# A change to a kernel

A Trainium2 kernel in Tile. Each change is traced through the code before it is run; then its result is given, and at the end why.

## The inputs

From the reference program:

~~~python
D_MODEL = 1024
BATCH = 1
SEQ = 512
DEPTH = 1
CTX_LEN = 256
GRID_W = 64
D_FOURIER = D_MODEL // 2
FOURIER_GROUPS = 4
FOURIER_GROUP_DIM = D_FOURIER // FOURIER_GROUPS
D_REC = D_MODEL - D_FOURIER
REC_HEADS = 4
REC_HEAD_DIM = D_REC // REC_HEADS
CHUNK = 64
SUB_CHUNK = 16
N_EXPERTS = 16
EC_CAPACITY_FACTOR = 2
D_EXPERT = 2816
NORM_EPS = 1e-6
D_IN = D_FOURIER + 5 * D_REC
N_ADA = 6
kernel_name = "hybrid_fnet_hgrn2_ec_moe_dit"
_drawn_inputs = setup_inputs
def setup_inputs(seed: int = 0) -> dict:
    key = jax.random.key(seed)
    ks = jax.random.split(key, 20)
    nrm = lambda k, shape, s: jax.random.normal(k, shape, jnp.float32) * s
    D = D_MODEL
    return {
        "x": nrm(ks[0], (BATCH, SEQ, D), 1.0),
        "c": nrm(ks[1], (BATCH, D), 1.0),
        "ctx": nrm(ks[2], (BATCH, CTX_LEN, D), 1.0),
        "c_ctx": nrm(ks[3], (D,), 1.0),
        "w_ada": nrm(ks[4], (DEPTH, D, N_ADA * D), 0.5 * D ** -0.5),
        "b_ada": nrm(ks[5], (DEPTH, N_ADA * D), 0.01),
        "g_mix": 1.0 + nrm(ks[6], (DEPTH, D), 0.02),
        "w_in": nrm(ks[7], (DEPTH, D, D_IN), D ** -0.5),
        "w_fourier": nrm(ks[8], (DEPTH, FOURIER_GROUPS, FOURIER_GROUP_DIM, FOURIER_GROUP_DIM), FOURIER_GROUP_DIM ** -0.5),
        "lb_logits": nrm(ks[9], (DEPTH + 1, 2, D_REC), 0.5),
        "g_rec": 1.0 + nrm(ks[10], (DEPTH, D_REC), 0.02),
        "w_out": nrm(ks[11], (DEPTH, D, D), D ** -0.5),
        "g_ffn": 1.0 + nrm(ks[12], (DEPTH, D), 0.02),
        "w_router": nrm(ks[13], (DEPTH, D, N_EXPERTS), D ** -0.5),
        "w_exp_gate": nrm(ks[14], (DEPTH, N_EXPERTS, D, D_EXPERT), D ** -0.5),
        "w_exp_up": nrm(ks[15], (DEPTH, N_EXPERTS, D, D_EXPERT), D ** -0.5),
        "w_exp_down": nrm(ks[16], (DEPTH, N_EXPERTS, D_EXPERT, D), D_EXPERT ** -0.5),
        "g_final": 1.0 + nrm(ks[17], (D,), 0.02),
    }
def setup_inputs(seed=0):
    import zlib
    import numpy as np
    out = dict(_drawn_inputs(seed))
    spreads = {}
    factors = {'ctx': 8.0,
     'c_ctx': 8.0,
     'b_ada': 5.599,
     'g_mix': 8.0,
     'lb_logits': 8.0,
     'g_rec': 8.0,
     'g_ffn': 8.0,
     'g_final': 2.871}
    for name, (base, spread) in spreads.items():
        noise = np.random.default_rng([zlib.crc32(name.encode()), seed]).standard_normal(out[name].shape)
        drawn = base * np.exp(spread * noise) if base else spread * noise
        out[name] = __import__('jax').numpy.asarray(drawn.astype(out[name].dtype))
    for name, factor in factors.items():
        out[name] = (out[name] * factor).astype(out[name].dtype)
    return out
~~~

## The kernel

This version passes the check below. Parts that the changes do not touch are left out, as marked.

~~~python
from contextlib import ExitStack
import numpy as np
import concourse.bass as bass
from concourse import mybir
from concourse._compat import with_exitstack
from concourse.masks import make_identity
F32 = mybir.dt.float32
F32R = mybir.dt.float32r
BF16 = mybir.dt.bfloat16
I32 = mybir.dt.int32
AF = mybir.ActivationFunctionType
ALU = mybir.AluOpType
AX = mybir.AxisListType
PSUM = bass.MemoryType.PSUM
P = 128
S = 512
CT = 256
D = 1024
NK = D // P
NH = 4
NE = 16
CAP = 64
DE = 2816
HALF = DE // 2
EPS = 1e-6
NROW = HALF // P
NSLOT_L = 7
NSLOT_R = 6
ADA_AT = (1, 4)
ADA_END = 5
TURN_AT = (6, 7)
WARM = (44, 0, 4, 0, 0)
TURN = 3.0
TURN1 = 1.3
INIT_AT = 4
CTXF = 3
C_COND = 0
C_BADA = 16
C_GMIX = 64
C_GFFN = 72
C_GREC = 80
C_GFIN = 84
C_VEC = 92
C_WR = 0
C_WF = 128
C_LB = 640
C_MAT = 656
K_CC = 0
K_SC = 128
K_MASK = 256
K_IOTA = 448
K_TRI = 512
K_ALL = 640
NPOS = S // 2 + 1
NEV = S // 4 + 1
def raw(ap, offset, dims):
    return bass.AP(ap.tensor, ap.offset + offset, [list(ap.ap[0])] + [list(d) for d in dims])
@with_exitstack
def hybrid_kernel(ctx: ExitStack, tc, x, ctxt, small, const, pos, w_ada, b_ada, w_in, w_out,
                  wg, wu, wd, out):
    nc = tc.nc
    nv, ns, ng, nt = nc.vector, nc.scalar, nc.gpsimd, nc.tensor
    ALL = slice(None)
    EN = mybir.EngineType
    front = ExitStack()
    ps = ctx.enter_context(tc.tile_pool(name="ps", bufs=1, space=PSUM))
    NB = {"acc": 4, "c": 2, "m": 1, "z": 1}
    def bank(tag, name):
        return ps.tile([P, 512], F32, tag=tag, bufs=NB[tag], name=name)
    pz = ctx.enter_context(tc.tile_pool(name="pz", bufs=1, side="left"))
    pk = tc.alloc_tile_pool(name="pk", bufs=1, side="left")
    p1b = tc.alloc_tile_pool(name="p1b", bufs=1, side="left")
    wst = tc.alloc_tile_pool(name="wst", bufs=1, side="right")
    hl = tc.alloc_tile_pool(name="hl", bufs=1, side="right")
    pc = tc.alloc_tile_pool(name="pc", bufs=1, side="left")
    sm = hl.tile([P, C_VEC], F32, name="sm")
    ns.dma_start(sm, small[:, :C_VEC])
    smm = hl.tile([P, C_MAT], F32, name="smm")
    cst = hl.tile([P, K_ALL], F32, name="cst")
    ident = pz.tile([P, P], F32, name="ident")
    make_identity(nc, ident)
    ones = pz.tile([P, 32], F32, name="ones")
    ng.memset(ones, 1.0)
    mhalf = pz.tile([P, 8], F32, name="mhalf")
    ng.memset(mhalf, -0.5)
    gt2b = pz.tile([P, 512], F32, name="gt2b")
    mask = cst[:, K_MASK:K_MASK + 192].rearrange("p (l t) -> p l t", l=6).bitcast(I32)
    one = ones[:, 0:1]
    def rms_scale(r_out, ss, n, width):
        nv.tensor_scalar(r_out, ss, 1.0 / width, EPS, op0=ALU.mult, op1=ALU.add)
        ng.tensor_tensor(r_out, r_out, mhalf[:, :n], op=ALU.pow)
    xlat = pk.tile([P, 4, D], F32, tag="rows", name="xlat")
    xctx = p1b.tile([P, 2, D], F32, tag="u", name="xctx")
    RB, SB = 4, 4
    def raw_tile(name):
        return wst.tile([P, 2, 512], F32, tag="raw", bufs=RB, name=name)
    def load_seg(col, kk, name):
        w = raw_tile(name)
        nc.sync.dma_start(w, w_in[kk * 256:(kk + 1) * 256, col:col + 512]
                          .rearrange("(a p) f -> p a f", p=P))
        return w
    def split_tile(w, name, low=None):
        wh = wst.tile([P, 2, 512], F32R, tag="wh", bufs=SB, name=f"{name}h")
        wl = wst.tile([P, 2, 512], F32R, tag="wl", bufs=SB, name=f"{name}l")
        ns.copy(wh, w)
        (low or nv).tensor_tensor(wl, w, wh.bitcast(F32), op=ALU.subtract)
        return wh, wl
    def mm3(o, a, b, start, stop):
        nt.matmul(o, lhsT=a[0], rhs=b[0], start=start, stop=False)
        nt.matmul(o, lhsT=a[1], rhs=b[0], start=False, stop=False)
        nt.matmul(o, lhsT=a[0], rhs=b[1], start=False, stop=stop)
    def pick(pair, sl):
        return (pair[0][sl], pair[1][sl])
    for i in range(4):
        nc.sync.dma_start(xlat[:, i, :], x[i * P:(i + 1) * P])
    cs = hl.tile([P, NK, 32], F32, name="cs")
    ng.memset(cs, 0.0)
    cond = sm[:, C_COND:C_COND + 16].rearrange("p (k r) -> p k r", r=2)
    csig = pz.tile([P, NK, 2], F32, name="csig")
    ns.activation(csig, cond, AF.Sigmoid)
    nv.tensor_tensor(cs[:, :, :2], cond, csig, op=ALU.mult)
    bada = sm[:, C_BADA:C_BADA + 48]
    def ada_mm(acc, k, j, w, n):
        nt.matmul(acc[32 * j:32 * j + 32, :n], lhsT=cs[:, k, :], rhs=w,
                  start=(k == 0), stop=(k == NK - 1), tile_position=(0, 32 * j))
    a1 = pz.tile([P, 2, NK], F32, name="a1")
    sh1 = pz.tile([P, 2, NK], F32, name="sh1")
    class AdaFirst:
        def __init__(self, n):
            self.n = n
            if n % 2 == 0:
                w = p1b.tile([P, 2, 4, 256], F32, tag="v", name=f"adaw{n}_v")
                self.w = [w[:, 0], w[:, 1]] + [pc.tile([P, 4, 256], F32, tag=f"fctx{d}", name=f"adaw{n}_{d}")
                                               for d in range(2)]
            else:
                self.w = [wst.tile([P, 4, 256], F32, tag="wh" if t % 2 else "wl", bufs=SB, name=f"adaw{n}_{t}")
                          for t in range(4)]
            for t, w in enumerate(self.w):
                k4, a = divmod(t, 2)
                c0 = a * D + n * 256
                nc.sync.dma_start(w, w_ada[k4 * 512:(k4 + 1) * 512, c0:c0 + 256].rearrange("(b p) d -> p b d", p=P))
        def part(self, t):
            if t == 0:
                self.acc = bank("m" if self.n == 0 else "z", f"adaA{self.n}")
            for b in range(4):
                for j in range(4):
                    ada_mm(self.acc, 4 * t + b, j, self.w[2 * t + j // 2][:, b, (j % 2) * P:(j % 2 + 1) * P], P)
        def finish(self):
            n = self.n
            hs = slice(2 * n, 2 * n + 2)
            row = pc.tile([P, P], F32, tag="gcc", bufs=2, name=f"adar{n}")
            nv.tensor_copy(row, self.acc[:, :P])
            tp = bank("m", f"adaT{n}")
            nt.transpose(tp[:, :P], row, ident)
            src = raw(tp[:], 0, [[1, 2], [32, 4]])
            t = pc.tile([P, 2, 2], F32, tag="adat", bufs=2, name=f"adat{n}")
            nv.tensor_tensor(t, src[:, :, 2:4], bada[:, 8 + 2 * n:10 + 2 * n][:, None].to_broadcast([P, 2, 2]),
                             op=ALU.add)
            nv.scalar_tensor_tensor(a1[:, :, hs], t, 1.0,
                                    sm[:, C_GMIX:C_GMIX + 8][:, None, hs].to_broadcast([P, 2, 2]),
                                    op0=ALU.add, op1=ALU.mult)
            nv.tensor_tensor(sh1[:, :, hs], src[:, :, 0:2], bada[:, hs][:, None].to_broadcast([P, 2, 2]),
                             op=ALU.add)
    fq = p1b.tile([P, NH, 3, S], F32, tag="fq", name="xT_")
    xT = fq.rearrange("p h a s -> p (h a s)").rearrange("p (k n) -> p k n", n=S + CT)
    ssq = pz.tile([P, 6], F32, name="ssq")
    rr = pz.tile([P, 6], F32, name="rr")
    def norm_rows(i, rows):
        junk = p1b.tile([P, D], F32, tag="gg", name=f"junk{i}")
        ns.activation(junk, rows, AF.Square, accum_out=ssq[:, i:i + 1])
        rms_scale(rr[:, i:i + 1], ssq[:, i:i + 1], 1, D)
        nv.tensor_scalar(rows, rows, rr[:, i:i + 1], None, op0=ALU.mult)
    def turn_lat(tp, k, i):
        nt.transpose(tp[:, i * P:(i + 1) * P], xlat[:, i, k * P:(k + 1) * P], ident)
    def evict_lat(tp, k):
        (ns.copy if k % 2 else nv.tensor_copy)(xT[:, k, :S], tp)
    def turn_ctx(k):
        tp = bank("c", f"xTc{k}")
        for a in range(2):
            for i in range(2):
                nt.transpose(tp[:, (2 * a + i) * P:(2 * a + i + 1) * P],
                             xctx[:, i, (k + a) * P:(k + a + 1) * P], ident)
        (ns.copy if k % 4 else nv.tensor_copy)(xT[:, k:k + 2, S:], tp.rearrange("p (a n) -> p a n", a=2))
    hlA = hl.tile([P, 2, 4, S], F32R, name="hlA")
    hl2 = tc.alloc_tile_pool(name="hl2", bufs=1, side="right")
    hlB = hl2.tile([P, 2, 4, S], F32R, name="hlB")
    def lat(k, sl=ALL):
        t = hlB if k < 4 else hlA
        return (t[:, 0, k % 4, sl], t[:, 1, k % 4, sl])
    hctx = (pc.tile([P, NK, CT], F32R, name="hctx_h"), pc.tile([P, NK, CT], F32R, name="hctx_l"))
    mods = pc.tile([P, 4, S], F32, tag="adaacc", name="mods")
    def modulate(k, r, between=None):
        src = xT[:, k, :S] if r == 0 else xT[:, k, S:]
        hi, lo = lat(k) if r == 0 else pick(hctx, (ALL, k))
        ns.activation(hi, src, AF.Identity, bias=sh1[:, r, k:k + 1], scale=a1[:, r, k:k + 1])
        m = mods[:, k % 4, :S if r == 0 else CT]
        nv.tensor_scalar(m, src, a1[:, r, k:k + 1], sh1[:, r, k:k + 1], op0=ALU.mult, op1=ALU.add)
        if between:
            between()
        nv.tensor_tensor(lo, m, hi.bitcast(F32), op=ALU.subtract)
    class Segment:
        def __init__(self, name, col, rows, with_ctx, low=None):
            self.name, self.col, self.rows, self.with_ctx = name, col, rows, with_ctx
            self.al, self.low = None, low
            self.loaded = {}
            self.parts = {}
            self.ahead, self.follow = False, None
        def split(self, kk, a, high=None, low=None):
            if kk not in self.loaded:
                self.load(kk)
            if a == 0:
                self.parts[kk] = [wst.tile([P, 2, 512], F32R, tag=t, bufs=SB, name=f"{self.name}{kk}{t}")
                                  for t in ("wh", "wl")]
            w, (wh, wl) = self.loaded[kk], self.parts[kk]
            (high or ns.copy)(wh[:, a], w[:, a])
            if low:
                low.tensor_tensor(wl[:, a], w[:, a], wh[:, a].bitcast(F32), op=ALU.subtract)
                return
            ng.tensor_tensor(wl[:, a], w[:, a], wh[:, a].bitcast(F32), op=ALU.subtract)
        def load(self, kk):
            self.loaded[kk] = load_seg(self.col, kk, f"{self.name}{kk}r")
        def units(self, kk):
            if self.al is None:
                self.al = [bank("acc", f"{self.name}_l{i}") for i in range(4)]
                self.ac = [bank("c", f"{self.name}_c{i}") for i in range(2)] if self.with_ctx else []
            if kk in self.parts:
                w2 = self.parts.pop(kk)
            else:
                if kk not in self.loaded:
                    self.load(kk)
                w2 = split_tile(self.loaded.pop(kk), f"{self.name}{kk}", self.low)
            for a in range(2):
                k = 2 * kk + a
                if self.ahead and kk + 1 < 4:
                    self.split(kk + 1, a)
                elif self.ahead and self.follow:
                    self.follow.split(0, a)
                st, sp = k == 0, k == NK - 1
                w = pick(w2, (ALL, a))
                for i in range(4):
                    cb = slice(i * P, (i + 1) * P)
                    if self.rows:
                        mm3(self.al[i], lat(k, cb), w, st, sp)
                    else:
                        mm3(self.al[i], pick(w, (ALL, cb)), lat(k), st, sp)
                    yield
                if self.with_ctx and self.rows:
                    for i in range(2):
                        mm3(self.ac[i], pick(hctx, (ALL, k, slice(i * P, (i + 1) * P))), w, st, sp)
                        yield
                elif self.with_ctx:
                    for i in range(4):
                        cb = slice(i * P, (i + 1) * P)
                        mm3(self.ac[i // 2][:, (i % 2) * CT:(i % 2 + 1) * CT],
                            pick(w, (ALL, cb)), pick(hctx, (ALL, k)),
                            st and i % 2 == 0, sp and i % 2 == 1)
                        if i % 2:
                            yield
        def step(self, kk):
            for _ in self.units(kk):
                pass
    class AdaGroup:
        def __init__(self, g):
            self.g, self.acc = g, None
        def step(self, k):
            g = self.g
            if self.acc is None:
                self.acc = pc.tile([P, 2, D], F32, tag="adaacc", name=f"adaacc{g}")
            w = (adabuf[0][:, 0:2], adabuf[0][:, 2:4], adabuf[1])[k % 3]
            nc.sync.dma_start(w, w_ada[k * P:(k + 1) * P, g * 2048:(g + 1) * 2048]
                              .rearrange("p (a d) -> p a d", a=2))
            for a in range(2):
                if k == 0:
                    nv.tensor_scalar(self.acc[:, a], w[:, a], cs[:, k, :1], None, op0=ALU.mult)
                else:
                    nv.scalar_tensor_tensor(self.acc[:, a], w[:, a], cs[:, k, :1], self.acc[:, a],
                                            op0=ALU.mult, op1=ALU.add)
        def finish(self):
            g = self.g
            brow = pc.tile([P, 512], F32, tag="gcc", bufs=2, name=f"brow{g}")
            ng.memset(brow, 0.0)
            for j in range(4):
                c0 = g * 2048 + j * 512
                ng.dma_start(brow[32 * j:32 * j + 1, :], b_ada[:, c0:c0 + 512])
            row = pc.tile([P, 512], F32, tag="gcc", bufs=2, name=f"adag{g}")
            acc = bank("z", f"ada{g}")
            for j in range(4):
                nt.matmul(acc[32 * j:32 * j + 32], lhsT=ones, rhs=self.acc[:, j // 2, (j % 2) * 512:(j % 2 + 1) * 512],
                          start=True, stop=True, tile_position=(0, 32 * j))
            nv.tensor_tensor(row, acc, brow, op=ALU.add)
            tp = bank("m", f"adagT{g}")
            for i in range(4):
                nt.transpose(tp[:, i * P:(i + 1) * P], row[:, i * P:(i + 1) * P], ident)
            return row, raw(tp[:], 0, [[32, 4], [P, 4]])
    sq = Segment("q", 512, False, False)
    sff = Segment("ff", 1536, False, True)
    sfb = Segment("fb", 2048, False, True)
    sv = Segment("v", 1024, True, True)
    sg = Segment("g", 2560, False, False, ng)
    su = Segment("u", 0, False, False, ng)
    opening = ExitStack()
    opening.enter_context(tc.manual_schedule(engines={EN.PE, EN.DVE, EN.Activation, EN.Pool, EN.SP}))
    idle = bank("z", "idle")
    def active(n):
        for _ in range(n):
            nt.transpose(idle[:, :P], ident, ident)
    active(WARM[0])
    ada = AdaFirst(0)
    for kk in range(2):
        sq.load(kk)
    tps = [bank("acc", f"xTp{k}") for k in range(4)]
    for i in range(4):
        norm_rows(i, xlat[:, i, :])
        for k in range(4):
            turn_lat(tps[k], k, i)
        active(WARM[1 + i])
        if i == 2:
            ada.part(0)
    for k in range(4):
        evict_lat(tps[k], k)
    ada.part(1)
    ada.finish()
    turned = {}
    for n in range(4):
        for k in (2 * n, 2 * n + 1):
            if n == 0:
                modulate(k, 0, lambda: sq.split(0, k, nv.tensor_copy, nv if k == 0 else ng))
            else:
                modulate(k, 0)
        for k in turned:
            evict_lat(turned[k], k)
        turned = {}
        if n < 3:
            ada = AdaFirst(n + 1)
            if n < 2:
                sq.load(n + 2)
        if n == 2:
            for i in range(2):
                nc.sync.dma_start(xctx[:, i, :], ctxt[i * P:(i + 1) * P])
            nc.sync.dma_start(smm, small[:, C_VEC:])
            nc.sync.dma_start(cst, const)
        for m, _ in enumerate(sq.units(n)):
            if n < 3 and m < 2:
                sq.split(n + 1, m)
            if n < 3 and m in ADA_AT:
                ada.part(ADA_AT.index(m))
            if n < 2 and m in TURN_AT:
                k = 4 + 2 * n + TURN_AT.index(m)
                turned[k] = bank("c", f"xTp{k}")
                for i in range(4):
                    turn_lat(turned[k], k, i)
            if n < 3 and m == ADA_END:
                ada.finish()
            if n == 3 and m == 0:
                for i in range(2):
                    norm_rows(4 + i, xctx[:, i, :])
    for k in range(0, NK, 2):
        turn_ctx(k)
    opening.close()
    lbl = smm[:, C_LB:C_LB + 16].rearrange("p (l q) -> p l q", l=2)
    lb = pz.tile([P, 2, NH], F32, name="lb")
    omlb = pz.tile([P, 2, NH], F32, name="omlb")
    lbt = pz.tile([P, 2, 8], F32, name="lbt")
    lbm = pz.tile([P, 8], F32, name="lbm")
    nv.tensor_tensor(lbm, lbl[:, 0, :], lbl[:, 1, :], op=ALU.max)
    nv.tensor_tensor(lbt, lbl, lbm[:, None, :].to_broadcast([P, 2, 8]), op=ALU.subtract)
    ns.activation(lbt, lbt, AF.Exp)
    nv.tensor_tensor(lbm, lbt[:, 0, :], lbt[:, 1, :], op=ALU.add)
    nv.reciprocal(lbm, lbm)
    nv.tensor_tensor(lb.rearrange("p a h -> p (a h)"), lbt[:, 0, :], lbm, op=ALU.mult)
    nv.tensor_scalar(omlb, lb, -1.0, 1.0, op0=ALU.mult, op1=ALU.add)
    for k in range(NK):
        modulate(k, 1)
    fq = p1b.tile([P, NH, 3, S], F32, tag="fq", name="fq")
    for i in range(NH):
        ns.activation(fq[:, i, 2, :], sq.al[i], AF.Sigmoid)
        nv.tensor_tensor(fq[:, i, 2, :], sq.al[i], fq[:, i, 2, :], op=ALU.mult)
    v_all = p1b.tile([P, 4, 512], F32, tag="v", name="v")
    v_lat = [v_all[:, i] for i in range(4)]
    s0 = p1b.tile([P, 2, NH, P], F32, name="s0")
    v_ctx = [pc.tile([P, 512], F32, name=f"vc{i}") for i in range(2)]
    fctx = [pc.tile([P, NH, CT], F32, tag=f"fctx{d}", name=f"fctx{d}") for d in range(2)]
    def gates_ctx(d, seg):
        for b in range(2):
            hs = slice(2 * b, 2 * b + 2)
            ns.activation(fctx[d][:, hs, :], seg.ac[b].rearrange("p (h n) -> p h n", h=2), AF.Sigmoid)
            for i in (2 * b, 2 * b + 1):
                nv.tensor_scalar(fctx[d][:, i, :], fctx[d][:, i, :], omlb[:, d, i:i + 1],
                                 lb[:, d, i:i + 1], op0=ALU.mult, op1=ALU.add)
    def gates_lat(d, seg, i):
        ns.activation(fq[:, i, d, :], seg.al[i], AF.Sigmoid)
        nv.tensor_scalar(fq[:, i, d, :], fq[:, i, d, :], omlb[:, d, i:i + 1], lb[:, d, i:i + 1],
                         op0=ALU.mult, op1=ALU.add)
    zero = pc.tile([P, CT], F32, name="zero")
    ng.memset(zero, 0.0)
    def ctx_states(d):
        gs = []
        for b in range(2):
            g = pc.tile([P, 2, CT], F32, tag="gcc", bufs=2, name=f"gcc{d}_{b}")
            ng.memset(g[:, :, CT - 1:CT] if d == 0 else g[:, :, 0:1], 1.0)
            for a in range(2):
                f = fctx[d][:, 2 * b + a, :]
                o, i_ = (g[:, a, CT - 2::-1], f[:, CT - 1:0:-1]) if d == 0 else (g[:, a, 1:], f[:, :CT - 1])
                nv.tensor_tensor_scan(o, i_, zero[:, :CT - 1], 1.0, ALU.mult, ALU.add)
            nv.scalar_tensor_tensor(g, fctx[d][:, 2 * b:2 * b + 2, :], -1.0, g, op0=ALU.add, op1=ALU.mult)
            gs.append(g)
        yield
        for b in range(2):
            tp = bank("m", f"kcT{d}_{b}")
            for a in range(2):
                for n in range(2):
                    nt.transpose(tp[:, (2 * a + n) * P:(2 * a + n + 1) * P], gs[b][:, a, n * P:(n + 1) * P], ident)
            kt = pc.tile([P, 4, P], F32, tag="kct", name=f"kct{d}_{b}")
            ns.copy(kt.rearrange("p a b -> p (a b)"), tp)
            yield
            so = bank("z", f"s0p{d}_{b}")
            for a in range(2):
                h = 2 * b + a
                for n in range(2):
                    nt.matmul(so[:, a * P:(a + 1) * P], lhsT=kt[:, 2 * a + n, :],
                              rhs=v_ctx[n][:, h * P:(h + 1) * P], start=(n == 0), stop=(n == 1))
            ns.activation(s0[:, d, 2 * b:2 * b + 2, :], so[:, :2 * P].rearrange("p (a e) -> p a e", a=2),
                          AF.Copy, scale=-1.0)
            yield
    adabuf = (pk.tile([P, 4, D], F32, tag="rows", name="adabuf0"),
              p1b.tile([P, 2, D], F32, tag="gg", name="adabuf1"))
    ag1, ag2 = AdaGroup(1), AdaGroup(2)
    for kk in range(4):
        sv.step(kk)
        ag1.step(2 * kk)
        ag1.step(2 * kk + 1)
    for i in range(4):
        ns.copy(v_lat[i], sv.al[i])
    for i in range(2):
        ns.copy(v_ctx[i], sv.ac[i])
    gt1b = hl.tile([P, D], F32, name="gt1b")
    arow1, atp = ag1.finish()
    sh2 = pz.tile([P, NK], F32, name="sh2")
    nv.tensor_copy(sh2.rearrange("p (j i) -> p j i", j=2), atp[:, 2:4, :])
    for j in range(2):
        src = arow1[32 * j:32 * j + 1, :]
        ns.dma_start(gt1b[:, j * 512:(j + 1) * 512],
                     bass.AP(src.tensor, src.offset, [list(src.ap[0]), [0, P], [1, 512]]))
    for kk in range(4):
        sff.step(kk)
        ag2.step(2 * kk)
        ag2.step(2 * kk + 1)
    gates_ctx(0, sff)
    for i in range(NH):
        gates_lat(0, sff, i)
    arow2, atp = ag2.finish()
    a2 = pz.tile([P, NK], F32, name="a2")
    nv.scalar_tensor_tensor(a2.rearrange("p (j i) -> p j i", j=2), atp[:, 0:2, :], 1.0,
                            sm[:, C_GFFN:C_GFFN + 8].rearrange("p (j i) -> p j i", j=2),
                            op0=ALU.add, op1=ALU.mult)
    for j in range(2):
        src = arow2[64 + 32 * j:65 + 32 * j, :]
        ns.dma_start(gt2b[64 * j:64 * j + 64, :],
                     bass.AP(src.tensor, src.offset, [list(src.ap[0]), [0, 64], [1, 512]]))
    cst0 = ctx_states(0)
    next(cst0)
    for kk in range(4):
        for n, _ in enumerate(sfb.units(kk)):
            if kk > 0 and n % 8 == 4:
                next(cst0, None)
    for _ in cst0:
        pass
    for i in range(2):
        gates_lat(1, sfb, i)
    gates_ctx(1, sfb)
    for i in range(2, NH):
        gates_lat(1, sfb, i)
    class Filler:
        def __init__(self):
            self.q = []
            self.due = []
            self.new = []
        def add(self, name, gen):
            self.q.append((name, gen))
        def post(self, fn):
            self.new.append(fn)
        def flush(self):
            for fn in self.due:
                fn()
            self.due, self.new = self.new, []
        def take(self, n):
            c = 0.0
            while n > 0 and self.q:
                try:
                    c = next(self.q[0][1]) or 0.65
# ... lines 491 to 498 left out
        def until(self, name):
            while any(nm == name for nm, _ in self.q):
                self.take(1)
    sg.ahead = su.ahead = True
    sg.follow = su
    for a in range(2):
        sg.split(0, a)
    gg = p1b.tile([P, NH, S], F32, tag="gg", name="gg")
    front.enter_context(tc.manual_schedule(engines={EN.PE, EN.DVE, EN.Activation, EN.Pool}))
    fill = Filler()
    early = pz.tile([P, 1], F32, name="early")
    ns.activation(early, fq[:, NH - 1, 1, :1], AF.Silu)
    def gate_out(i):
        ns.activation(gg[:, i, :], sg.al[i], AF.Silu)
    def g_units():
        for kk in range(4):
            for n, _ in enumerate(sg.units(kk)):
                if kk == 3 and n >= 4:
                    fill.post(lambda i=n - 4: gate_out(i))
                yield
# ... lines 519 to 522 left out
    ph = tc.alloc_tile_pool(name="ph", bufs=1, side="left", reuse_waits="tile")
    mr = pk.tile([P, 2, NH, S], F32R, tag="rows", name="mr")
    mrh = [mr[:, 0, h, :] for h in range(NH)]
    mrl = [mr[:, 1, h, :] for h in range(NH)]
    HEADS = {}
    INIT = {}
    def head_init(h):
        f, q = fq[:, h, 0:2, :], fq[:, h, 2, :]
        X = ph.tile([P, 4, S], F32, tag="X", bufs=2, name=f"X{h}")
        kms = {}
        def merge(B, g):
            if g == 0:
                kms[B] = ph.tile([P, S], F32, tag="km", bufs=2, name=f"km{h}_{B}")
            ns.copy(kms[B].rearrange("p (n g b) -> p n g b", g=2, b=B)[:, :, g, :],
                    X[:, 3 * g, :].rearrange("p (n g b) -> p n g b", g=2, b=B)[:, :, g, :])
        ks = ph.tile([P, S], F32, tag="ks", bufs=1, name=f"ks{h}")
        Ts = [f]
        n = S // 2
        while n >= 4:
            Ts.append(ph.tile([P, 2, n], F32, tag=f"T{S // n}", bufs=1 if n >= S // 8 else 2, name=f"T{h}_{S // n}"))
            n //= 2
        def decay(i):
            v = Ts[i].rearrange("p s (n g) -> p s n g", g=2)
            (ng if i < 3 else nv).tensor_tensor(Ts[i + 1], v[:, :, :, 0], v[:, :, :, 1], op=ALU.mult)
        nv.tensor_tensor(X[:, 1, :], f[:, 1, :], q, op=ALU.mult)
        ns.activation(X[:, 0, :], f[:, 0, :], AF.Identity, bias=one, scale=-1.0)
# ... lines 549 to 560 left out
    def head_scores(h):
        X, ks, kms, merge, Ts, decay = INIT.pop(h)
        f, q = fq[:, h, 0:2, :], fq[:, h, 2, :]
        at = ph.tile([P, 4, P], F32, tag="at", bufs=2, name=f"at{h}")
        dg = ph.tile([P, 4, 32], F32, tag="dg", bufs=2, name=f"dg{h}")
        def quads(l, kf, qf):
            b = bank("c", f"sc{h}_{l}")
            for c in range(4):
                for qd in range(4):
                    t0 = c * P + qd * 32
                    nt.matmul(b[32 * qd:32 * qd + 32, 32 * c:32 * c + 32],
                              lhsT=kf(t0), rhs=qf(t0), start=True, stop=True,
                              tile_position=(0, 32 * qd))
            return b[:, :P].rearrange("p (c t) -> p c t", c=4)
        def take_scores(l, sc):
            if l == 1:
                ns.copy(dg, sc)
            else:
                nv.copy_predicated(dg, mask[:, l][:, None, :].to_broadcast([P, 4, 32]), sc)
        B = 1
        l = 1
        while B < P:
# ... lines 583 to 588 left out
            else:
                sc = bank("c", f"sc{h}_b{B}")
                nq = P // B
                for c in range(4):
                    for qd in range(nq):
# ... lines 594 to 596 left out
                        nt.matmul(sc[B * qd:B * qd + B, B * c:B * c + B],
                                  lhsT=X[:, ksl, t0:t0 + B], rhs=X[:, qsl, tq:tq + B],
                                  start=True, stop=True, tile_position=(0, B * qd))
            n = S // (2 * B)
            XA = X[:, 0:2, :].rearrange("p s (n g b) -> p s n g b", g=2, b=B)[:, :, :, 0, :]
            XB = X[:, 2:4, :].rearrange("p s (n g b) -> p s n g b", g=2, b=B)[:, :, :, 1, :]
# ... lines 603 to 628 left out
    def head_out(h):
        X, T, at = HEADS.pop(h)
        hc = slice(h * P, (h + 1) * P)
        st = ph.tile([P, 2, 3, P], F32, tag="st", name=f"st{h}")
        order = ((0, 1, 2), (3, 2, 1))
        kts = []
        def turn_keys(d):
            tp = bank("mz"[d], f"ktp{h}_{d}")
            for i, c in enumerate(order[d]):
                nt.transpose(tp[:, i * P:(i + 1) * P], X[:, 3 * d, c * P:(c + 1) * P], ident)
            kt = ph.tile([P, 3, P], F32, tag="kt", bufs=2, name=f"kt{h}_{d}")
            kts.append(kt)
            fill.post(lambda: ns.copy(kt.rearrange("p a b -> p (a b)"), tp[:, :384]))
        def states(d):
            dp = bank("mz"[d], f"dS{h}_{d}")
            for i, c in enumerate(order[d]):
                nt.matmul(dp[:, i * P:(i + 1) * P], lhsT=kts[d][:, i, :], rhs=v_lat[c][:, hc],
                          start=True, stop=True)
            def update():
                for i, c in enumerate(order[d]):
                    prev = s0[:, d, h, :] if i == 0 else st[:, d, i - 1, :]
                    nv.scalar_tensor_tensor(st[:, d, i, :], prev, T[:, d, c:c + 1],
                                            dp[:, i * P:(i + 1) * P], op0=ALU.mult, op1=ALU.add)
            fill.post(update)
# ... lines 653 to 659 left out
        for c in range(4):
# ... lines 661 to 663 left out
            sb = s0[:, 1, h, :] if c == 3 else st[:, 1, 2 - c, :]
            nt.matmul(oc, lhsT=at[:, c, :], rhs=v_lat[c][:, hc], start=True, stop=False)
            nt.matmul(oc, lhsT=X[:, 2, tk], rhs=sf, start=False, stop=False)
            nt.matmul(oc, lhsT=X[:, 1, tk], rhs=sb, start=False, stop=True)
            if c == 1:
                yield
        y = ph.tile([P, 4, P], F32, tag="y", name=f"y{h}")
        ss = ph.tile([P, 4], F32, tag="oss", name=f"oss{h}")
        rh = ph.tile([P, 4], F32, tag="orr", name=f"orr{h}")
        tmp = ph.tile([P, S], F32, tag="ytmp", name=f"ytmp{h}")
        def squares():
            for c in range(4):
                ns.activation(y[:, c, :], op[:, c * P:(c + 1) * P], AF.Square, accum_out=ss[:, c:c + 1])
        def scaled():
            for c in range(4):
                ns.activation(y[:, c, :], op[:, c * P:(c + 1) * P], AF.Copy, scale=rh[:, c:c + 1])
        def gated():
            nv.scalar_tensor_tensor(tmp, op, sm[:, C_GREC + h:C_GREC + h + 1], gg[:, h, :],
                                    op0=ALU.mult, op1=ALU.mult)
# ... lines 683 to 692 left out
        yield
        (nv if h == NH - 1 else ng).tensor_tensor(mrl[h], tmp, mrh[h].bitcast(F32), op=ALU.subtract)
        yield
    raws, wos = {}, {}
    def load_out(k):
        raws[k] = raw_tile(f"wo{k}r")
        nc.sync.dma_start(raws[k].rearrange("p a f -> p (a f)"), w_out[k * P:(k + 1) * P, :])
    def gate_cols(k, a, eng):
        eng.tensor_tensor(raws[k][:, a], raws[k][:, a], gt1b[:, a * 512:(a + 1) * 512], op=ALU.mult)
    def split_high(k, a):
        if a == 0:
            wos[k] = [wst.tile([P, 2, 512], F32R, tag=t, bufs=SB, name=f"wo{k}{t}") for t in ("wh", "wl")]
        ns.copy(wos[k][0][:, a], raws[k][:, a])
    def split_low(k, a, eng):
        wh, wl = wos[k]
        eng.tensor_tensor(wl[:, a], raws[k][:, a], wh[:, a].bitcast(F32), op=ALU.subtract)
# ... lines 709 to 711 left out
    def out_mm(i, k, hf):
        mm3(oacc[i][hf], pick(mix[k], (ALL, slice(i * P, (i + 1) * P))), pick(wos[k], (ALL, hf)),
            k == 0, k == NK - 1)
    FT = {}
    H = S // 2
    def after_u():
        u_sb = p1b.tile([P, NH, S], F32, tag="u", name="u_sb")
        def wo_step(k, n):
            if n in (0, 2):
                gate_cols(k, n // 2, nv if k < 3 else ng)
            elif n in (3, 5):
                split_high(k, n // 4)
            elif n in (4, 6):
                split_low(k, n // 6, ng)
        for kk in range(4):
            for n, _ in enumerate(su.units(kk)):
                if kk == 3 and n >= 4:
                    fill.post(lambda i=n - 4: ns.copy(u_sb[:, i, :], su.al[i]))
                if kk == 2 and n == 0:
                    hl2.release()
                    FT["pt"] = pt = tc.alloc_tile_pool(name="pt", bufs=1, side="right", reuse_waits="tile")
                    ptab = pt.tile([P, 2, 2, NPOS], F32, name="ptab")
                    nc.sync.dma_start(ptab, pos.rearrange("p (a b n) -> p a b n", a=2, b=2))
                if n == 0:
                    load_out(kk)
# ... lines 737 to 739 left out
        ab = pt.tile([P, 2, 512], F32, name="ab")
        folds, fts, rs, o = {}, {}, {}, {}
        def prep(a):
            pb = bank("acc", f"abp{a}")
            nt.matmul(pb, lhsT=cst[:, K_CC + a * P:K_CC + (a + 1) * P], rhs=smm[:, C_WF:C_WF + 512],
                      start=True, stop=True)
            fill.post(lambda: ns.copy(ab[:, a, :], pb))
        def fold(g, eng):
            u = u_sb[:, g, :]
            fe = pt.tile([P, H], F32, tag="fe", bufs=2, name=f"fe{g}")
            be = pt.tile([P, 2], F32, tag="be", bufs=4, name=f"be{g}")
            ng.memset(fe[:, 0:1], 0.0)
            eng.tensor_tensor(fe[:, 1:], u[:, 1:H], u[:, S - 1:H:-1], op=ALU.add)
            eng.tensor_tensor(u[:, S - 1:H:-1], u[:, 1:H], u[:, S - 1:H:-1], op=ALU.subtract)
            eng.tensor_tensor(be[:, 0:1], u[:, 0:1], u[:, H:H + 1], op=ALU.add)
            eng.tensor_tensor(be[:, 1:2], u[:, 0:1], u[:, H:H + 1], op=ALU.subtract)
            folds[g] = fe, be
        def turned(g):
            fe, u = folds[g][0], u_sb[:, g, :]
            tp = bank("acc", f"fdT{g}")
            for a, src in enumerate((fe[:, :P], fe[:, P:], u[:, H:H + P], u[:, H + P:])):
                nt.transpose(tp[:, a * P:(a + 1) * P], src, ident)
            fts[g] = pt.tile([P, 4, P], F32, tag="fdt", bufs=2, name=f"fdt{g}")
            fill.post(lambda: ns.copy(fts[g].rearrange("p a b -> p (a b)"), tp))
        def positions(g):
            ft, be = fts[g], folds[g][1]
            rs[g] = r = pt.tile([P, 2, NPOS], F32, tag="pq", bufs=2, name=f"pq{g}")
# ... lines 767 to 773 left out
            def evict():
                ns.activation(r[:, 0, :NEV], pps[0][:, :NEV], AF.Identity, bias=be[:, 0:1])
                ns.activation(r[:, 0, NEV:], pps[0][:, NEV:NPOS], AF.Identity, bias=be[:, 1:2])
                ns.copy(r[:, 1, :], pps[1][:, :NPOS])
            fill.post(evict)
        def channels(g):
            o[g] = []
            for a in (1, 0):
                pp = bank("acc", f"fo{g}_{a}")
                nt.matmul(pp[:, :NPOS], lhsT=ab[:, a, g * P:(g + 1) * P], rhs=rs[g][:, a, :],
                          start=True, stop=True)
                o[g].append(pp)
            fill.post(lambda: ns.copy(rs[g][:, 1, :], o[g][0][:, :NPOS]))
            fill.post(lambda: out_rows(g))
        def out_rows(g):
            oc, bs = o[g][1], rs[g][:, 1, :]
            tmp = fts[g].rearrange("p a b -> p (a b)")
            nv.tensor_tensor(tmp[:, 0:H + 1:2], oc[:, :NEV], bs[:, :NEV], op=ALU.subtract)
            nv.tensor_tensor(tmp[:, 1:H:2], oc[:, NEV:NPOS], bs[:, NEV:NPOS], op=ALU.subtract)
            nv.tensor_tensor(tmp[:, S - 2:H:-2], oc[:, 1:NEV - 1], bs[:, 1:NEV - 1], op=ALU.add)
            nv.tensor_tensor(tmp[:, S - 1:H:-2], oc[:, NEV:NPOS], bs[:, NEV:NPOS], op=ALU.add)
        def out_split(g, low):
            tmp = fts[g].rearrange("p a b -> p (a b)")
            if low:
                ng.tensor_tensor(mf[:, 1, g, :], tmp, mf[:, 0, g, :].bitcast(F32), op=ALU.subtract)
            else:
                ns.copy(mf[:, 0, g, :], tmp)
        def out(i, k):
            for hf in range(2):
                out_mm(i, k, hf)
                yield 0.65
# ... lines 805 to 807 left out
        prep(1)
        fill.post(lambda: fold(1, ng))
        yield -0.43
        for g in (0, 2):
# ... lines 812 to 824 left out
            if g == 0:
                fill.post(lambda: fold(3, ng))
                fill.post(lambda: wo_step(3, 4))
            yield -1.7
# ... lines 829 to 832 left out
            channels(g + 1)
            fill.post(lambda g=g: out_split(g, False))
            yield 0.85
            yield 0
            fill.post(lambda g=g: out_split(g, True))
            fill.post(lambda g=g: out_split(g + 1, False))
            yield 0
            fill.post(lambda g=g: out_split(g + 1, True))
            yield -0.1
        for i in range(2):
# ... lines 843 to 847 left out
    def all_scores():
        for h in range(NH):
            scores = head_scores(h)
            while True:
                for _ in range(2):
                    fill.flush()
                if next(scores, 0) == 0:
                    break
                yield
            OUTS.append(Steps(head_out(h), (0.65, 1.3, 1.3, 1.3, 0, 0.43)))
    class Steps:
        def __init__(self, gen, costs=()):
            self.gen, self.costs, self.n = gen, costs, 0
        def cost(self):
            return self.costs[self.n] if self.n < len(self.costs) else 0
        def step(self):
            self.n += 1
            return next(self.gen, self) is not self
    OUTS, INITS = [], []
    def step_all():
        for lst in (OUTS, INITS):
            for g in list(lst):
                if not g.step():
                    lst.remove(g)
    PE = [0.0]
    def fill_to(t, n=99):
        while PE[0] < t and fill.q and n:
            n -= 1
            c = fill.take(1)
            PE[0] += abs(c)
            if c < 0:
                break
    for _ in head_init(0):
        fill.take(1)
    for n, _ in enumerate(all_scores()):
        PE[0] += 1.1 if n % 7 == 2 else 0.55
        if n % 7 == INIT_AT and n < 21:
            INITS.append(Steps(head_init(n // 7 + 1)))
        for g in OUTS:
# ... lines 887 to 902 left out
    for k in range(4, NK):
        load_out(k)
        for a in range(2):
            gate_cols(k, a, ng)
    front.close()
    front.enter_context(tc.manual_schedule(engines={EN.PE}))
# ... lines 909 to 912 left out
    px = tc.alloc_tile_pool(name="px", bufs=1, side="left", reuse_waits="tile")
    acc_x = px.tile([P, 4, D], F32, name="acc_x")
    wl_pool = tc.alloc_tile_pool(name="wl", bufs=1, side="left", reuse_waits="tile")
    nc.sync.dma_start(acc_x, x.rearrange("(i p) d -> p i d", p=P))
    oacc[3] = [bank("z", "op3_0"), bank("m", "op3_1")]
    for i in (2, 3):
# ... lines 919 to 926 left out
    pq = tc.alloc_tile_pool(name="pq", bufs=1, side="right")
    w2 = pq.tile([P, NK, NE], F32, name="w2")
    nv.tensor_tensor(w2, wr, a2[:, :, None].to_broadcast([P, NK, NE]), op=ALU.mult)
    aff = pz.tile([P, 4, NE], F32, name="aff")
    posm = pz.tile([P, 4, NE], F32, name="posm")
    rr2 = pz.tile([P, 4], F32, name="rr2")
    ss2 = pz.tile([P, 4], F32, name="ss2")
    mx = pz.tile([P, 4], F32, name="mx")
    sme = pz.tile([P, 4], F32, name="sme")
    b16 = pz.tile([P, NE], F32, name="b16")
    tri = pq.tile([P, 2, P], BF16, name="tri")
    nv.tensor_copy(tri[:, 0, :], cst[:, K_TRI:K_TRI + P])
    ng.memset(tri[:, 1, :], 1.0)
    iota = pz.tile([P, CAP], F32, name="iota")
    nv.tensor_copy(iota, cst[:, K_IOTA:K_IOTA + CAP])
    gcol = pz.tile([P, NK], F32, name="gcol")
    nv.tensor_copy(gcol, sm[:, C_GFIN:C_GFIN + NK])
    sh2r = pq.tile([P, NK, P], F32, tag="x2t", bufs=2, name="sh2r")
    ng.tensor_copy(sh2r, sh2[:, :, None].to_broadcast([P, NK, P]))
    cand = [pq.tile([NE, (CAP if i else 0) + P], F32, name=f"cand{i}") for i in range(4)]
    junk2 = pq.tile([P, D], F32, name="junk2")
    ssh = pq.tile([P, 4, 2], F32, name="ssh")
    x2ts = {}
    def finish(i, hf):
        for k in range(4, NK, 2):
            for kk in (k, k + 1):
                out_mm(i, kk, hf)
            if k + 2 < NK:
                yield
        hs = slice(hf * 512, (hf + 1) * 512)
        nv.tensor_tensor(acc_x[:, i, hs], oacc[i][hf], acc_x[:, i, hs], op=ALU.add)
        ns.activation(junk2[:, hs], acc_x[:, i, hs], AF.Square, accum_out=ssh[:, i, hf:hf + 1])
        yield
    def turn_rows(i, hf):
        if hf == 0:
            x2ts[i] = pq.tile([P, NK, P], F32, tag="x2t", bufs=2, name=f"x2t{i}")
        tp = bank("acc" if i < 3 else "c", f"x2tp{i}_{hf}")
        for a in range(4):
            k = 4 * hf + a
            nt.transpose(tp[:, a * P:(a + 1) * P], acc_x[:, i, k * P:(k + 1) * P], ident)
        (nv.tensor_copy if hf and i == 3 else ns.copy)(x2ts[i][:, 4 * hf:4 * hf + 4].rearrange("p a n -> p (a n)"), tp)
    def scale(i):
        r = rr2[:, i:i + 1]
        nv.tensor_scalar(r, ssh[:, i, 0:1], ssh[:, i, 1:2], 1.0 / D, op0=ALU.add, op1=ALU.mult)
        nv.tensor_scalar(r, r, EPS, None, op0=ALU.add)
        ng.tensor_tensor(r, r, mhalf[:, :1], op=ALU.pow)
    def logits(i):
        lp = bank("acc", f"lp{i}")
        for k in range(NK):
            nt.matmul(lp[:, :NE], lhsT=x2ts[i][:, k, :], rhs=w2[:, k, :], start=(k == 0), stop=(k == NK - 1))
        af = aff[:, i, :]
        nv.scalar_tensor_tensor(af, lp[:, :NE], rr2[:, i:i + 1], b16, op0=ALU.mult, op1=ALU.add)
        nv.tensor_reduce(mx[:, i:i + 1], af, axis=AX.X, op=ALU.max, negate=True)
        ns.activation(af, af, AF.Exp, bias=mx[:, i:i + 1], accum_out=sme[:, i:i + 1])
        nv.reciprocal(sme[:, i:i + 1], sme[:, i:i + 1])
        nv.tensor_scalar(af, af, sme[:, i:i + 1], None, op0=ALU.mult)
    def aff_rows(i):
        tp = bank("acc", f"affT{i}")
        nt.transpose(tp[:NE, :P], aff[:, i, :], ident)
        nv.tensor_copy(cand[i][:, CAP if i else 0:], tp[:NE, :P])
    m8 = pq.tile([NE, CAP // 8, 8], F32, name="m8")
    def top(n):
        for r in range(CAP // 8):
            o = cand[n + 1][:, 8 * r:8 * r + 8] if n < 3 else m8[:, r]
            nv.max(o, cand[n])
            if n < 3 or r < CAP // 8 - 1:
                nv.match_replace(cand[n], o, cand[n], -1.0)
    def router_shift():
        bp = bank("acc", "b16p")
        for k in range(NK):
            nt.matmul(bp[:, :NE], lhsT=sh2r[:, k, :], rhs=wr[:, k, :], start=(k == 0), stop=(k == NK - 1))
        ns.copy(b16, bp[:, :NE])
# ... lines 999 to 1019 left out
    xn = pk.tile([P, 4, D], F32, tag="rows", name="xn")
# ... lines 1021 to 1028 left out
    ge = pq.tile([P, 4, NE], F32, name="ge")
    tied = pq.tile([P, 4, 2, NE], BF16, name="tied")
# ... lines 1031 to 1039 left out
    need = pq.tile([P, NE], F32, name="need")
    tie = pq.tile([P, 4, NE], F32, name="tie")
# ... lines 1042 to 1052 left out
    wr_pool = tc.alloc_tile_pool(name="wr", bufs=1, side="right", reuse_waits="tile")
    nslot = NSLOT_L + NSLOT_R
    cnt = [0]
    def slot(name):
        i = cnt[0] % nslot
        cnt[0] += 1
        return (wl_pool if i < NSLOT_L else wr_pool).tile([P, DE], F32, tag=f"w{i}", name=name)
    ahead = {}
    def load_slot(src, name):
        if name in ahead:
            return ahead.pop(name)
        t = slot(name)
        nc.sync.dma_start(t, src)
        return t
    for n in range(nslot):
        w, nm = (wg, "g") if n < NK else (wu, "u")
        ahead[f"{nm}w0_{n % NK}"] = load_slot(w[0, n % NK * P:(n % NK + 1) * P, :], f"{nm}w0a_{n % NK}")
    pe = tc.alloc_tile_pool(name="pe", bufs=1, side="right", reuse_waits="tile")
    CH = ((0, 512), (512, 512), (1024, 384))
    def gather(xst, oh, e, k):
        if e == 0:
            gather.gp, o = bank("c", f"gp{e}_{k}"), 0
        else:
            if k % 4 == 0:
                gather.gp = bank("m", f"gp{e}_{k}")
            o = (k % 4) * P
        for i in range(4):
            nt.matmul(gather.gp[:, o:o + P], lhsT=xn[:, i, k * P:(k + 1) * P],
                      rhs=oh[:, i].rearrange("p a j -> p (a j)"), start=(i == 0), stop=(i == 3))
        ns.activation(xst[:, k].rearrange("p a j -> p (a j)"), gather.gp[:, o:o + P], AF.Identity,
                      bias=sh2[:, k:k + 1], scale=a2[:, k:k + 1])
    xst = None
    for e in range(NE):
        fresh = e % 2 == 0
        if fresh:
            oh = pe.tile([P, 4, 2, CAP], F32, tag="oh", name=f"oh{e}")
# ... lines 1089 to 1091 left out
            xst = pe.tile([P, NK, 2, CAP], F32, tag="xst", name=f"xst{e}")
            if e > 0:
                for k in range(NK):
                    gather(xst, oh, e, k)
        def up(w, name, first=False):
            b = [bank("acc", f"{name}{e}_{i}") for i in range(3)]
            if first:
                gather(xst, oh, e, 0)
            for k in range(NK):
                if first and k + 1 < NK:
                    gather(xst, oh, e, k + 1)
                t = load_slot(w[e, k * P:(k + 1) * P, :], f"{name}w{e}_{k}")
# ... lines 1104 to 1109 left out
        hid = pe.tile([P, HALF], F32, tag="hid", name=f"hid{e}")
# ... lines 1111 to 1115 left out
        ohg = pe.tile([P, 4, 2, CAP], F32, tag="ohg", name=f"ohg{e}")
# ... lines 1117 to 1123 left out
        oht = pe.tile([P, S], F32, tag="oht", name=f"oht{e}")
# ... lines 1125 to 1128 left out
        hidT = pe.tile([P, NROW, P], F32, tag="hidT", name=f"hidT{e}")
# ... lines 1130 to 1140 left out
        for s8 in range(8):
# ... lines 1142 to 1151 left out
            for r, dh, c0, n, o in runs:
                nt.matmul(db[64 * dh:64 * dh + 64, c0:c0 + n], lhsT=hidT[:, r, 64 * ih:64 * ih + 64],
                          rhs=t[:, o:o + n], start=(ih == 0 and r == 0),
                          stop=(ih == 1 and r == NROW - 1), tile_position=(0, 64 * dh))
        ye = pe.tile([P, 512], F32, tag="ye", name=f"ye{e}")
        nv.tensor_tensor(ye, db, gt2b, op=ALU.mult)
        for i in range(4):
            for dh in range(2):
                cb = bank("c", f"cb{e}_{i}_{dh}")
                hs = slice(64 * dh, 64 * dh + 64)
                nt.matmul(cb, lhsT=oht[hs, i * P:(i + 1) * P], rhs=ye[hs, :], start=True, stop=True,
                          tile_position=(64 * dh, 0))
                ds_ = slice(dh * 512, (dh + 1) * 512)
                nv.tensor_tensor(acc_x[:, i, ds_], cb, acc_x[:, i, ds_], op=ALU.add)
    gt2f = pe.tile([P, D], F32, tag="xst", name="gt2f")
    for a in range(2):
        for b in range(2):
            (ns.copy if a else ng.tensor_copy)(gt2f[64 * a:64 * a + 64, b * 512:(b + 1) * 512],
                                               gt2b[64 * b:64 * b + 64, :])
    gfin = pe.tile([P, HALF], F32, tag="hid", name="gfin")
# ... lines 1172 to 1176 left out
    ssf = pe.tile([P, 4, 5], F32, name="ssf")
    rf = pe.tile([P, 4], F32, name="rf")
    junkf = pe.tile([P, S], F32, tag="ohg", name="junkf")
    wdq = wd[NE - 1].rearrange("(h p r) d -> p h r d", h=2, p=P)
    BLOCKS = ((0, 256), (256, 256), (512, 256), (768, 128), (896, 128))
    def down_last(n):
# ... lines 1183 to 1185 left out
        for ih in range(2):
            if ih % nh == 0:
                t = slot(f"dw{NE - 1}_{n}_{ih}").rearrange("p (h r c) -> p h r c", h=nh, c=w)
            for r0, r1 in ((0, 4), (4, 8), (8, NROW)) if n == 4 else ((0, 6), (6, NROW)):
                nc.sync.dma_start(t[:, ih % nh, r0:r1], wdq[:, ih, r0:r1, c0:c0 + w])
            for r in range(NROW):
                hs = slice(64 * (r % 2), 64 * (r % 2) + 64)
                nt.matmul(db[hs, :w], lhsT=hidT[:, r, 64 * ih:64 * ih + 64], rhs=t[:, ih % nh, r, :],
                          start=(ih == 0 and r < 2), stop=(ih == 1 and r >= NROW - 2),
                          tile_position=(0, 64 * (r % 2)))
            if ih == 0:
                yield db
    def combine_last(n, db):
# ... lines 1199 to 1201 left out
        ye = pe.tile([P, 256], F32, tag="ye", name=f"yq{n}")
        nv.tensor_tensor(ye[:, :w], db[:, :w], gt2f[:, cs_], op=ALU.mult)
        nb = 2 if end else 512 // w
        for b in range(0, 4, nb):
            cb = bank("c", f"cq{n}_{b}")
            for a in range(nb):
                nt.matmul(cb[:, a * w:(a + 1) * w], lhsT=oht[:, (b + a) * P:(b + a + 1) * P], rhs=ye[:, :w],
                          start=True, stop=True)
            xs = acc_x[:, b:b + nb, cs_]
            nv.tensor_tensor(xs, cb[:, :nb * w].rearrange("p (a c) -> p a c", a=nb), xs, op=ALU.add)
            for i in range(b, b + nb):
                ns.activation(junkf[:, :w], acc_x[:, i, cs_], AF.Square, accum_out=ssf[:, i, n:n + 1])
            if not end:
                ng.tensor_tensor(xn[:, b:b + nb, cs_], xs, gfin[:, None, cs_].to_broadcast([P, nb, w]),
                                 op=ALU.mult)
                continue
# ... lines 1218 to 1220 left out
            for i in range(b, b + nb):
# ... lines 1222 to 1226 left out
                nv.scalar_tensor_tensor(xn[:, i, cs_], acc_x[:, i, cs_], r, gfin[:, cs_],
                                        op0=ALU.mult, op1=ALU.mult)
                (ns if i % 2 else nc.sync).dma_start(out[i * P:(i + 1) * P, :], xn[:, i, :])
    front.enter_context(tc.manual_schedule(engines={mybir.EngineType.PE}))
    last = None
# ... lines 1232 to 1270 left out
def kernel(**inputs):
# ... lines 1272 to 1287 left out
    ins = {
        "x": a["x"].reshape(S, D), "ctxt": a["ctx"].reshape(CT, D), "small": small,
        "const": cst, "pos": posf,
        "w_ada": a["w_ada"].reshape(D, 6 * D), "b_ada": a["b_ada"].reshape(1, 6 * D),
# ... lines 1292 to 1294 left out
    }
    nc = _bacc.Bacc("TRN2", target_bir_lowering=False, num_devices=1)
    arrays, args = {}, []
    for name, v in ins.items():
        v = np.ascontiguousarray(v)
        arrays[f"in_{name}_dram"] = v
        args.append(nc.dram_tensor(f"in_{name}_dram", v.shape, mybir.dt.from_np(v.dtype),
                                   kind="ExternalInput").ap())
    args.append(nc.dram_tensor("out_0_dram", (S, D), F32, kind="ExternalOutput").ap())
# ... lines 1304 to 1308 left out
~~~

## The check

Each version is built for the chip and then run in the instruction-level simulator with its race detector on. The run must end, and the outputs must be finite and agree with the reference within bounds. A version can fail by a data race, a semaphore race, a deadlock, NaN or inf, wrong values, a read of memory that it has not written, or a refusal by the build. The simulator fills memory that was never written with NaN and refuses most reads of bytes that still belong to an earlier tile. Tile gives a tile its slot at its first write; tiles of one tag take their slots in the order in which the code first writes them, while other ready work may be reordered; a deadlock over slots is found when the kernel is built.

## Change 1, to the kernel above

~~~diff
--- before.py
+++ after.py
@@ -29,6 +29,9 @@
 ADA_AT = (1, 4)
 ADA_END = 5
 TURN_AT = (6, 7)
+CTX_NORM = (1, 7)
+CTX_TURN = ((2, 2), (2, 4), (3, 1), (3, 3))
+CTX_MOD = ((2, 6), (3, 0), (3, 2), (3, 4))
 WARM = (44, 0, 4, 0, 0)
 TURN = 3.0
 TURN1 = 1.3
@@ -293,9 +296,9 @@
                 nt.transpose(tp[:, i * P:(i + 1) * P], row[:, i * P:(i + 1) * P], ident)
             return row, raw(tp[:], 0, [[32, 4], [P, 4]])
     sq = Segment("q", 512, False, False)
-    sff = Segment("ff", 1536, False, True)
-    sfb = Segment("fb", 2048, False, True)
-    sv = Segment("v", 1024, True, True)
+    sff = Segment("ff", 1536, False, True, ng)
+    sfb = Segment("fb", 2048, False, True, ng)
+    sv = Segment("v", 1024, True, True, ng)
     sg = Segment("g", 2560, False, False, ng)
     su = Segment("u", 0, False, False, ng)
     opening = ExitStack()
@@ -334,9 +337,10 @@
             ada = AdaFirst(n + 1)
             if n < 2:
                 sq.load(n + 2)
+            if n == 1:
+                for i in range(2):
+                    nc.sync.dma_start(xctx[:, i, :], ctxt[i * P:(i + 1) * P])
         if n == 2:
-            for i in range(2):
-                nc.sync.dma_start(xctx[:, i, :], ctxt[i * P:(i + 1) * P])
             nc.sync.dma_start(smm, small[:, C_VEC:])
             nc.sync.dma_start(cst, const)
         for m, _ in enumerate(sq.units(n)):
@@ -351,11 +355,15 @@
                     turn_lat(turned[k], k, i)
             if n < 3 and m == ADA_END:
                 ada.finish()
-            if n == 3 and m == 0:
+            if (n, m) == CTX_NORM:
                 for i in range(2):
                     norm_rows(4 + i, xctx[:, i, :])
-    for k in range(0, NK, 2):
-        turn_ctx(k)
+            if (n, m) in CTX_TURN:
+                turn_ctx(2 * CTX_TURN.index((n, m)))
+            if (n, m) in CTX_MOD:
+                k = 2 * CTX_MOD.index((n, m))
+                modulate(k, 1)
+                modulate(k + 1, 1)
     opening.close()
     lbl = smm[:, C_LB:C_LB + 16].rearrange("p (l q) -> p l q", l=2)
     lb = pz.tile([P, 2, NH], F32, name="lb")
@@ -369,8 +377,6 @@
     nv.reciprocal(lbm, lbm)
     nv.tensor_tensor(lb.rearrange("p a h -> p (a h)"), lbt[:, 0, :], lbm, op=ALU.mult)
     nv.tensor_scalar(omlb, lb, -1.0, 1.0, op0=ALU.mult, op1=ALU.add)
-    for k in range(NK):
-        modulate(k, 1)
     fq = p1b.tile([P, NH, 3, S], F32, tag="fq", name="fq")
     for i in range(NH):
         ns.activation(fq[:, i, 2, :], sq.al[i], AF.Sigmoid)
~~~

### Trace

1. The diff, hunk by hunk.
- Constants: `CTX_NORM`, `CTX_TURN`, `CTX_MOD`, pairs (n, m) of the opening loop.
- `sff`, `sfb`, `sv` get `low=ng`: the subtract in `split_tile` moves from VectorE to GpSimd; tags "raw", "wh", "wl".
- The two `xctx` loads (p1b, tag "u", SP queue) move from n == 2 to n == 1.
- `norm_rows(4 + i, ...)` moves from (3, 0) to (1, 7): `junk` (tag "gg"), `ssq`, `rr`, `xctx`.
- `turn_ctx` moves into the loop: PSUM tag "c" (2 banks), `xT[:, k:k + 2, S:]`.
- `modulate(k, 1)` moves into the loop under the manual schedule: `a1`, `sh1`, `mods`, `hctx`; the later loop is removed.

2. Is every pair reached? `sq` has `with_ctx` False, so `units` yields once per i for each a: 2 × 4 = 8 yields, m = 0..7. The largest m used are 7 at (1, 7), 6 at (2, 6), 4 at (3, 4); all occur. `CTX_TURN` gives k = 0, 2, 4, 6, each covering k and k + 1. `CTX_MOD` gives k = (0,1), (2,3), (4,5), (6,7). All eight k are turned once and modulated once. The norm runs once, so `xctx` is not scaled twice.

3. Is `xctx` written before it is read? `if n == 1:` stands inside `if n < 3:` ahead of `sq.units(1)`. It writes `xctx[:, 0]` and `xctx[:, 1]`; the first read is at (1, 7). `xctx` is the first tile of tag "u". On the SP queue the loads follow the four loads of `AdaFirst(2)` and `sq.load(3)`. `AdaFirst(2)` takes tags "v", "fctx0", "fctx1", last read by `ada.part(1)` before the loop. `sq.load(3)` is the fourth "raw" tile against RB = 4. Nothing ahead on the queue needs the norm, so the ScalarE Square that waits for these loads can be met.

4. The norm at (1, 7). `junk4` and `junk5` take the one "gg" slot after `junk3`; each has a single write and no reader, so the slot passes along ScalarE. `ssq[:, 4:5]`, `ssq[:, 5:6]` are written by `accum_out`, `rr` by `rms_scale`, both of width 6. The in-place scale of `xctx` precedes the first `turn_ctx` at (2, 2) in the code, and Tile generates the semaphores for these accesses.

5. Are the two "c" banks free? Order of first writes:
- (0,6) `xTp4`, (0,7) `xTp5`; evicted at the head of n = 1.
- (1,6) `xTp6`, (1,7) `xTp7`; evicted at the head of n = 2 by `for k in turned: evict_lat(turned[k], k)`.
- (2,2) `xTc0` needs a bank of `xTp6` or `xTp7`, whose evicts are earlier in the code. (2,4) `xTc2` likewise needs a bank whose evict is earlier in the code.
- (3,1) `xTc4` follows `xTc0`, evicted inside `turn_ctx` itself; (3,3) `xTc6` follows `xTc2`.
`n < 2 and m in TURN_AT` adds no "c" tile at n = 2 or 3. Never more than two are live, and each release precedes the next claim in program order, so the fixed engine orders form no cycle. `sv.ac` then takes both banks after their evicts.

6. Do the transposes disturb an open accumulation? `sq.al` sits in four "acc" banks, `ada.acc` in "z" for n ≥ 1, `adaT` in "m". The Trainium skill, "PSUM — Partial Sum Buffer", states that a first matmul clears the written-bits of only the bank holding its output. The transposes write "c" banks alone, four disjoint 128-column blocks, 4 × 128 = 512 fp32, one bank, with nothing accumulated. Each `xTc` bank has one reading engine: VectorE for k = 0, 4, ScalarE for k = 2, 6.

7. Who writes what `modulate(k, 1)` reads?
- (2,6), k = 0, 1: `xT[:, 0:2, S:]` from (2,2); `a1[:, :, 0:2]`, `sh1` from the `finish` before the loop.
- (3,0), k = 2, 3: `xT` from (2,4); `a1[:, :, 2:4]` from `AdaFirst(1).finish` at (0,5).
- (3,2), k = 4, 5: `xT` from (3,1); `a1[:, :, 4:6]` from (1,5).
- (3,4), k = 6, 7: `xT` from (3,3); `a1[:, :, 6:8]` from (2,5).
`finish` writes `a1[:, :, hs]` and `sh1[:, :, hs]` for both r, so row r = 1 is present each time. Every writer comes first.

8. Does sharing `mods[:, k % 4]` corrupt a latent value? The head of n = 2 uses slots 0, 1 (k = 4, 5); (2,6) uses 0, 1 again. The head of n = 3 uses slots 2, 3 (k = 6, 7); (3,0) uses 2, 3, (3,2) 0, 1, (3,4) 2, 3. Each call writes `m` and consumes it in `nv.tensor_tensor(lo, m, hi.bitcast(F32), ...)` before returning; `between` is None here. No value lives across calls. The latent columns `xT[:, k, :S]` are disjoint from `S:`, with 8 × 768 = 6144 = 4 × 3 × 512 elements.

9. The removed block. The old `modulate(k, 1)` loop held the last reads of `xT_` (tag "fq") and `mods` (tag "adaacc"). These now end at (3,4), earlier, so `fq` and `adaacc1` receive their slots sooner. The Exp on `lbt` and the Sigmoid on `sq.al[i]` become neighbours on ScalarE and share no data. `hctx` is complete before `sv.step(0)` reads it. The move adds no tile or tag; `hctx_h` and `hctx_l` have tags of their own in `pc`.

10. Is the GpSimd subtract legal? `(low or nv).tensor_tensor(wl, w, wh.bitcast(F32), op=ALU.subtract)`: `w`, `wh`, `wl` are all `wst` tiles in SBUF, shape [128, 2, 512], so the ban on GpSimd touching PSUM is not met. The Trainium skill, "GPSIMD Engine Reference", gives the ordinary elementwise path as fp32 and has each core work on its own 16 partitions; inputs and output use the same partitions, and the inputs come from a DMA and from ScalarE. On a float32r output from GpSimd the Trainium skill does not say; the printed `Segment.split` writes that very operand form with `ng.tensor_tensor(wl[:, a], ...)`, and the subtraction computed is unchanged.

11. Can the longer Pool queue block? New neighbours include `ng.memset(zero)`, `ng.memset(brow)`, the `brow` DMAs and the `g` memsets (tag "gcc", 2 slots). `brow1` and `adag1` follow `adar2`, `adar3`. `brow2` needs `brow1` freed by `nv.tensor_tensor(row, acc, brow, ...)`. `gcc0_0` and `gcc0_1` need `brow2` and `adag2`, the latter freed by the `gt2b` DMAs. None of these releases depends on an `sfb` split, which the code places later. The "wl" tiles: q0..q3 and the ada tiles are released by matmuls of the opening; v0..v3, ff0..ff3, fb0..fb3 each take a slot freed by an earlier tile. Contention for the port shared with VectorE costs time only.

12. Weighing. No fault was found in the printed lines: all pairs are reached, writers precede readers, and the "c" banks never exceed two live tiles. The riskiest new access is `modulate(6, 1)` at (3,4), reading `xT[:, 6, S:]` and `a1[:, 1, 6:7]`; it is closed by `turn_ctx(6)` at (3,3) and `if n < 3 and m == ADA_END: ada.finish()` at (2,5). The remaining risk is a slot deadlock in the freely scheduled part with the splits on GpSimd, for which step 11 found no cycle. The version is expected to pass.

Verdict before the run: it passes the check (chance of passing: 88 in 100).

### Result

The version passed the check.

## Why change 1 passed

A near version read memory that it had not written, or went out of bounds:

~~~text
RuntimeError: Attempt to read data for sbuf tensor xctx_91 (id: 14) accessed memory that's uninitialized
~~~

From that version to this one:

~~~diff
--- before.py
+++ after.py
@@ -335,10 +335,10 @@
         turned = {}
         if n < 3:
-            if n == 2:
-                for i in range(2):
-                    nc.sync.dma_start(xctx[:, i, :], ctxt[i * P:(i + 1) * P])
             ada = AdaFirst(n + 1)
             if n < 2:
                 sq.load(n + 2)
+            if n == 1:
+                for i in range(2):
+                    nc.sync.dma_start(xctx[:, i, :], ctxt[i * P:(i + 1) * P])
         if n == 2:
             nc.sync.dma_start(smm, small[:, C_VEC:])
@@ -378,6 +378,4 @@
     nv.tensor_tensor(lb.rearrange("p a h -> p (a h)"), lbt[:, 0, :], lbm, op=ALU.mult)
     nv.tensor_scalar(omlb, lb, -1.0, 1.0, op0=ALU.mult, op1=ALU.add)
-    for k in range(NK):
-        modulate(k, 1)
     fq = p1b.tile([P, NH, 3, S], F32, tag="fq", name="fq")
     for i in range(NH):
~~~

The riskiest place was the order between the loads of `xctx` and its first read. The change moves `norm_rows(4 + i, xctx[:, i, :])` to `CTX_NORM = (1, 7)`, the last yield of `sq.units(1)`. Its first instruction, `ns.activation(junk, rows, AF.Square, ...)`, reads `xctx`. The rule comes from the code and the check: the write of a tile must stand before its first read in program order, since Tile draws dependencies from the accesses already traced. The line that keeps it is `if n == 1:` around the two `nc.sync.dma_start(xctx[:, i, :], ...)`, placed ahead of `for m, _ in enumerate(sq.units(n))`.

The near version kept these loads under `if n == 2:`, one trip later than the norm at (1, 7). The Square then had no earlier writer to wait for, and the message says so: a read of `xctx_91` from memory that is uninitialized. The message names the tensor, not the instruction; the Square of `norm_rows(4, ...)` is likely the reader, being the first read of `xctx` in the code. The second hunk, the leftover `modulate(k, 1)` loop, reads `xT` and not `xctx`, so it does not bear on this fault. In the original kernel the loads at n == 2 were safe because the norm ran at `n == 3 and m == 0`. What the near version would do on a chip was not run.

The trace in hindsight. Step 3 decided it: the loads under `if n == 1:` precede the first read of `xctx` at (1, 7), exactly the order the near version broke. One detail of step 3 is false: the tile of tag "v" in `AdaFirst(0)` is last read by `ada.part(0)`, and only "fctx0" and "fctx1" by `ada.part(1)`; both calls stand before the loop, so the conclusion of the step holds. Step 12 named `modulate(6, 1)` at (3,4) as the riskiest access, while the near run points to the norm's read of `xctx`. The result settles, for the build and the simulator, the doubt in steps 11 and 12 about a slot deadlock with the splits on GpSimd, and the doubt in step 10 about a float32r output from GpSimd for those three segments. No step rested on left-out lines.

To carry over. When a consumer is moved to an earlier (n, m) step of an unrolled loop, check that the load of every tile it reads is issued at an earlier point in the code, and move the load's trip condition with it.
